# A change to a kernel

A Trainium2 kernel in raw Bass. Each change is traced through the code before it is run; then its result is given, and at the end why.

## The inputs

From the reference program:

~~~python
D_MODEL = 1024
BATCH = 1
SEQ = 256
DEPTH = 2
N_A_LAYERS = DEPTH // 2
N_B_LAYERS = DEPTH - N_A_LAYERS
N_DENSE = (DEPTH + 1) // 2
N_MOE = DEPTH // 2
D_RNN = D_MODEL
RNN_BLOCKS = 8
RNN_BLOCK_W = D_RNN // RNN_BLOCKS
CONV_W = 4
LRU_C = 8.0
HEAD_DIM = 64
N_Q_HEADS = D_MODEL // HEAD_DIM
N_KV_HEADS = 4
GROUP = N_Q_HEADS // N_KV_HEADS
WINDOW = 128
BLOCK = 128
ROPE_THETA = 10000.0
D_FF = 3 * D_MODEL
N_EXPERTS = 8
TOP_K = 2
D_FF_EXPERT = 7 * D_MODEL // 2
EPS = 1e-6
F32 = jnp.float32
kernel_name = "hybrid_rglru_yoco_swa_sink_moe"
~~~

The reference program's inputs, by name, type and shape:

~~~text
x: float32 [1, 256, 1024]
c: float32 [1, 1024]
positions: int32 [1, 256]
ada_w: float32 [2, 1024, 6144]
ada_b: float32 [2, 6144]
mix_norm: float32 [2, 1024]
ffn_norm: float32 [2, 1024]
a_w_in: float32 [1, 1024, 2048]
a_conv_w: float32 [1, 4, 1024]
a_conv_b: float32 [1, 1024]
a_gx_w: float32 [1, 8, 128, 128]
a_gx_b: float32 [1, 1024]
a_ga_w: float32 [1, 8, 128, 128]
a_ga_b: float32 [1, 1024]
a_lambda: float32 [1, 1024]
a_w_out: float32 [1, 1024, 1024]
kv_norm: float32 [1024]
kv_ada_w: float32 [1024, 2048]
kv_ada_b: float32 [2048]
w_kv: float32 [1024, 512]
k_norm: float32 [64]
b_w_q: float32 [1, 1024, 1024]
b_q_norm: float32 [1, 64]
b_sinks: float32 [1, 16]
b_w_o: float32 [1, 1024, 1024]
f_w_gu: float32 [1, 1024, 6144]
f_w_down: float32 [1, 3072, 1024]
m_router: float32 [1, 1024, 8]
m_w_gu: float32 [1, 8, 1024, 7168]
m_w_down: float32 [1, 8, 3584, 1024]
~~~

## The kernel

This version passes the check below. Parts that the changes do not touch are left out, as marked.

~~~python
import math
from contextlib import ExitStack
import concourse.bass as bass
from concourse import mybir
F32 = mybir.dt.float32
I32 = mybir.dt.int32
F32R = mybir.dt.float32r
BF16 = mybir.dt.bfloat16
ALU = mybir.AluOpType
ACT = mybir.ActivationFunctionType
AX = mybir.AxisListType
P = 128
D = 1024
SEQ = 256
KC = D // P
NB = SEQ // P
D_FF = 3 * D
FE = 7 * D // 2
E = 8
HD = 64
NH = D // HD
# ... lines 22 to 24 left out
CAP = 96
NBLK = -(-SEQ // CAP)
# ... lines 27 to 29 left out
UC = 512
PAIRS_DENSE = D_FF // (2 * P)
TB = 32
TBLKS = CAP // TB
SW = FE // 2
SUPERS = FE // SW
ROWS = SW // P
SEG = SW // 4
# ... lines 38 to 43 stand in the diff
SLOT_RANK = (0, 3, 4, 1, 5, 6, 2)
FEW = 3
CAP_FEW = 64
BLOCKS = [TBLKS] + [2 if r < FEW else TBLKS for r in SLOT_RANK]
ROW_PICK = 4
# ... lines 49 to 51 left out
class Signal:
    def __init__(self, sem):
        self.sem, self.n = sem, 0
    def up(self, ins):
        ins.then_inc(self.sem, 1)
        self.n += 1
def build(nc, x, c, positions, inv_freq, ada_w, ada_b, mix_norm, ffn_norm, a_w_in, a_conv_w, a_conv_b,
          a_gx_w, a_gx_b, a_ga_w, a_ga_b, a_lambda, a_w_out, kv_norm, kv_ada_w, kv_ada_b, w_kv,
          k_norm, b_w_q, b_q_norm, b_sinks, b_w_o, f_w_gu, f_w_down, m_router, m_w_gu, m_w_down, out):
    ctx = ExitStack()
    with ctx:
        def sb(name, shape, dt=F32):
            return ctx.enter_context(nc.sbuf_tensor(name, shape, dt))
        def sem(name):
            return ctx.enter_context(nc.semaphore(name))
        ring_all = sb("ring", [P, RING * SLOT])
        ring = [ring_all[:, i * SLOT:(i + 1) * SLOT] for i in range(RING)]
        xT = sb("xT", [P, KC, SEQ])
        A = sb("A", [P, KC, SEQ])
# ... lines 71 to 80 left out
        ones = sb("ones", [P, P])
        mean_w = sb("mean_w", [P, P])
        before = sb("before", [P, P], BF16)
        ones_b = sb("ones_b", [P, P], BF16)
        mask = sb("mask", [P, 3 * P])
        iota = sb("iota", [P, NBLK * CAP])
# ... lines 87 to 99 left out
        sinks = sb("sinks", [P, NH])
        half_pi = sb("half_pi", [P, 1])
        ssq = sb("ssq", [P, 2, 8])
        mx = sb("mx", [P, NH, 2])
        nm = sb("nm", [P, NH, 2])
        sm = sb("sm", [P, NH, 2])
        es = sb("es", [P, NH, 2])
        rt_w = sb("rt_w", [P, KC, E])
        rt = sb("rt", [P, 12, NB, E + 1])
        rts = sb("rts", [P, 8, NB])
# ... lines 110 to 116 left out
        bank = [psum[:, i, :] for i in range(8)]
        with ExitStack() as region:
            def shared(name, shape, dt=F32):
                return region.enter_context(nc.sbuf_tensor(name, shape, dt))
            H = shared("H", [P, KC, SEQ])
            G = shared("G", [P, KC, SEQ])
            B = shared("B", [P, KC, SEQ])
            C = shared("C", [P, KC, SEQ])
            Dd = shared("Dd", [P, KC, SEQ])
            dup = shared("dup", [P, 1024])
            spare = shared("spare", [P, 1024])
            rtmp = shared("rtmp", [P, UC])
            kT = shared("kT", [P, NKV, SEQ])
            vt = shared("vt", [P, NB, NKV * HD])
            sqb = shared("sqb", [P, 2, UC])
            qw = shared("qw", [P, 2, UC])
        with ExitStack() as region:
            dhi = shared("dhi", [P, WB, 1024], F32R)
            fh = shared("fh", [P, KC, SEQ], F32R)
            fl = shared("fl", [P, KC, SEQ], F32R)
            dlo = shared("dlo", [P, WB, 1024], F32R)
            gh = shared("gh", [P, 2, 2, SEQ], F32R)
            gl = shared("gl", [P, 2, 2, SEQ], F32R)
        with ExitStack() as region:
            xe = shared("xe", [P, 2, KC, CAP])
            sg = shared("sg", [P, 3, SEG])
            hs = shared("hs", [P, 3, SEG])
            hT = shared("hT", [P, 2, ROWS, CAP])
            y = shared("y", [P, D])
            acc = shared("acc", [P, NB, D])
            unshared = shared("unshared", [P, 256])
            late_acc = shared("late_acc", [P, 2, UC])
# ... lines 149 to 154 stand in the diff
            turned = shared("turned", [P, SEQ], F32R)
            y_hi = shared("y_hi", [P, D], F32R)
        ada_acc = lambda v: (sqb if v % 4 < 2 else qw)[:, v % 2, :]
        cpad = dup[:, 0:32 * KC].rearrange("p (k m) -> p k m", k=KC)
        cpad_late = spare[:, 768:1024].rearrange("p (k m) -> p k m", k=KC)
        iota_i = rtmp[:, 0:NBLK * CAP].bitcast(I32)
# ... lines 161 to 168 left out
        htok = A[:, :, :].rearrange("p k n -> p (k n)").rearrange("p (b n) -> p b n", b=NB)
# ... lines 170 to 174 left out
        row_ms, row_rms, row_rstd = mx[:, 0, :], mx[:, 1, :], mx[:, 2, :]
        g2row = xT[:, 0:4, :].rearrange("p k n -> p (k n)")
        orow = xT[:, 4:8, :].rearrange("p k n -> p (k n)")
        sel = mask[:, 0:NB * CAP].rearrange("p (b n) -> p b n", b=NB)
        selg = rms[:, 0:NB * CAP].rearrange("p (b n) -> p b n", b=NB)
        selT = rstd[0:CAP, :]
# ... lines 181 to 187 left out
        CB = P
        CB_FFN, CB_KVN, CB_CONVW, CB_CONVB, CB_GXB, CB_GAB, CB_LAM, CB_C = (
            CB, CB + 16, CB + 24, CB + 56, CB + 64, CB + 72, CB + 80, CB + 88)
        NB_ROWS = 96
        par_in = sem("par_in")
# ... lines 193 to 198 stand in the diff
        cols_ready = sem("cols_ready")
        x_tp = sem("x_tp")
        xb_full = sem("xb_full")
        gate_full = sem("gate_full")
        gate_free = sem("gate_free")
# ... lines 204 to 259 left out
        pv_mm = sem("pv_mm")
# ... lines 261 to 268 left out
        rt_a = sem("rt_a")
        rt_d = sem("rt_d")
# ... lines 271 to 273 left out
        ms_ready = sem("ms_ready")
        root_done = sem("root_done")
        rstd_ready = sem("rstd_ready")
        ht_done = sem("ht_done")
# ... lines 278 to 284 stand in the diff
        add_mm = sem("add_mm")
        added = sem("added")
        cpad_ready = sem("cpad_ready")
        late_mm = sem("late_mm")
        late_done = sem("late_done")
        g2_bias_in = sem("g2_bias_in")
        g2_mm = sem("g2_mm")
        g2_done = sem("g2_done")
# ... lines 293 to 295 left out
        y_ready = sem("y_ready")
# ... lines 297 to 305 left out
        unit_used = sem("unit_used")
        silu_ready = sem("silu_ready")
# ... lines 308 to 314 left out
        def moe_part(gu, down, kind, t, c):
            if kind == "d":
                rows_of = down[SW * t:SW * t + SW, :].rearrange("(p i) n -> p (i n)", p=P)
                return rows_of[:, SW * c:SW * c + SW]
            c0 = SW * t + (FE if kind == "u" else 0)
            return gu[c * P:(c + 1) * P, c0:c0 + SW]
        def job_raw(slot):
            return ring_all[:, SW * slot:SW * slot + SW]
        def job_pair(gu, down, kind, t, c, i):
            at = SW * (i % JOB_SLOTS)
            dst = ring_all[:, at:at + 2 * SW]
            if kind == "d":
                rows_of = down[SW * t:SW * t + SW, :].rearrange("(p i) n -> p (i n)", p=P)
                return dst, rows_of[:, SW * c:SW * c + 2 * SW]
            c0 = SW * t + (FE if kind == "u" else 0)
            return (dst.rearrange("p (k n) -> p k n", k=2),
                    gu[c * P:(c + 2) * P, c0:c0 + SW].rearrange("(k p) n -> p k n", p=P))
# ... lines 332 to 425 left out
        for t in range(PAIRS_DENSE):
            unit(("gu", t), gate_up_of(f_w_gu[0], D_FF, t), (dlo_ready, dense_steps.index((t, 3)) + 1))
            if t % 2:
                unit(("down", t // 2), down_of(f_w_down[0], t // 2), (dlo_ready, dense_steps.index((t, 5)) + 1))
# ... lines 430 to 439 left out
        U0 = len(units)
        full_at, sofar = [], [0] * RING
        for u in range(U0):
            s = (u - U0) % RING
# ... lines 444 to 461 stand in the diff
            return [last_use[U0 - RING + s] for s in range(first, last + 1)]
        acc_tasks = 6
        ACC_FREE_AT = {T: T // 2 + 1 for T in range(6)}
        def after(eng, sem, v):
# ... lines 466 to 469 left out
        def more_jobs(eng, job, **how):
# ... lines 471 to 473 left out
            with eng.If(most > CAP):
                with eng.Fori(0, E) as e:
                    n = eng.value_load(cnt_i[0:1, bass.ds(e, 1)], min_val=0, max_val=SEQ)
                    with eng.If(n > CAP):
                        for b in range(1, NBLK):
                            j = eng.snap(reg, min_val=E, max_val=E * NBLK)
                            job(j, e, b, **how)
                            eng.reg_add(reg, reg, 1)
        def dense_raw(t, part):
# ... lines 483 to 490 stand in the diff
        y_banks = psum[:, 6:8, :].rearrange("p b n -> p (b n)")
        listed = rank[:, 2, :, :]
        pieces = [(n, i) for i in range(2) for n in range(NB)]
        picked = lambda e, k: psum[:, 3 + k // 4, (k % 4) * CAP:(k % 4) * CAP + TB * BLOCKS[e]]
# ... lines 495 to 501 left out
        xrow_bank = lambda n, half: bank[((3, 1), (4, 5))[n][half]]
# ... lines 503 to 516 left out
        def _(sp):
            sp.dma_start(xin[:, 0:NB, :], x[0].rearrange("(b p) n -> p b n", p=P)).then_inc(x_in, 16)
            for dst, r, src in rows[:ROWS_ON_SP]:
                v = src.rearrange("(r n) -> r n", n=P)
                sp.dma_start(dst[r:r + v.shape[0], :], v).then_inc(par_in, 16)
            for u, parts in enumerate(units):
                s = full_at[u][0]
                if u >= RING:
                    sp.wait_ge(*last_use[u - RING])
                for dst, src in parts:
                    sp.dma_start(dst(ring[s]), src).then_inc(ring_full[s], 16)
                if u == RING - 1:
                    with nc.allow_non_contiguous_dma(reason="256 positions, one per partition"):
                        sp.dma_start(pos_i[:, :], positions[0].rearrange("(b p) -> p b", p=P)).then_inc(misc_in, 16)
                    sp.dma_start(inv_bc[:, :], inv_freq.to_broadcast([P, HD // 2])).then_inc(misc_in, 16)
                    sp.dma_start(kg[:, :], k_norm[None, :].to_broadcast([P, HD])).then_inc(misc_in, 16)
                    sp.dma_start(qg[:, :], b_q_norm.to_broadcast([P, HD])).then_inc(misc_in, 16)
                    sp.dma_start(sinks[:, :], b_sinks.to_broadcast([P, NH])).then_inc(misc_in, 16)
                    sp.dma_start(rt_w[:, :, :], m_router[0].rearrange("(k p) e -> p k e", p=P)).then_inc(misc_in, 16)
            taken = {FIRST: (m_w_gu[0][FIRST], m_w_down[0][FIRST])}
            def weights_of(e):
                if e not in taken:
                    if e == 1:
                        sp.wait_ge(order_ready, 1)
                    at = sp.value_load(order_i[0:1, e - 1:e], min_val=0, max_val=E - 1)
                    taken[e] = (m_w_gu[0][bass.ds(at, 1)].rearrange("o r n -> (o r) n"),
                                m_w_down[0][bass.ds(at, 1)].rearrange("o r n -> (o r) n"))
                return taken[e]
            for s, (kind, e, t) in enumerate(moe_sets):
                for c in range(PER_SET):
# ... lines 547 to 553 stand in the diff
                sp.dma_start(out[0][n * P:(n + 1) * P, cols_of_i], acc[:, n, cols_of_i]).then_inc(out_set, 16)
            sp.wait_ge(out_set, 16 * len(pieces))
            def job(j, e, blk=0):
                gu = m_w_gu[0][bass.ds(e, 1)].rearrange("o r n -> (o r) n")
                down = m_w_down[0][bass.ds(e, 1)].rearrange("o r n -> (o r) n")
                for s, (kind, _, t) in enumerate(job_sets):
                    for c in range(0, PER_SET, 2):
                        i = PER_SET * s + c
                        sp.wait_ge(unit_used, j * UNITS + (i - JOB_SLOTS + 2))
                        dst, src = job_pair(gu, down, kind, t, c, i)
                        sp.dma_start(dst, src).then_inc(unit_full[i % JOB_SLOTS], 16)
                for n in range(NB):
                    rows_n = out[0][n * P:(n + 1) * P, :]
                    if n:
                        sp.wait_ge(orow_out, j * 32 + (16 * n - 32 * E))
                    sp.dma_start(orow[:, :], rows_n).then_inc(orow_in, 16)
                    sp.wait_ge(orow_done, j * 4 + (2 * n + 2 - 4 * E))
                    sp.dma_start(rows_n, orow[:, :]).then_inc(orow_out, 16)
            sp.wait_ge(cnt_ready, 1)
            more_jobs(sp, job)
        @block.gpsimd
        def _(pool):
            made = Signal(consts)
# ... lines 577 to 581 left out
            do(nc.gpsimd.memset(ones[:, :], 1.0))
            do(nc.gpsimd.memset(mean_w[:, :], 1.0 / D))
            do(nc.gpsimd.memset(cpad[:, :, :], 0.0))
            do(nc.gpsimd.affine_select(out=ident[:, :], in_=ones[:, :], compare_op=ALU.is_equal, fill=0.0, base=0,
                                       pattern=[[-1, P]], channel_multiplier=1))
            do(nc.gpsimd.affine_select(out=sums[:, :], in_=ones[:, :], compare_op=ALU.is_gt, fill=0.0, base=0,
                                       pattern=[[1, P]], channel_multiplier=-1))
            do(nc.gpsimd.tensor_copy(before[:, :], sums[:, :]))
            do(nc.gpsimd.tensor_copy(ones_b[:, :], ones[:, :]))
# ... lines 591 to 595 left out
            do(nc.gpsimd.iota(iota_i[:, :], pattern=[[1, NBLK * CAP]], base=0, channel_multiplier=0))
# ... lines 597 to 601 left out
            for e in range(E):
                for n in range(NB):
                    nc.gpsimd.tensor_scalar(pick[:, n, e, :], iota[:, 0:CAP], listed[:, n, e:e + 1], None,
                                            ALU.is_equal).then_inc(pick_ready, 1)
        @block.scalar
        def _(act):
            step = Signal(act_step)
            def then(ins, signal=None):
                s = signal or step
                s.up(ins)
                act.wait_ge(s.sem, s.n)
# ... lines 613 to 661 left out
            def ada_copy(v):
# ... lines 663 to 665 left out
                nc.scalar.activation(sums[:, :], bank[2 + v % 2][:, 0:P], ACT.Copy).then_inc(ada_rowed, 1)
# ... lines 667 to 708 left out
            def dense_hi(n):
                t, part = dense_steps[n]
                if part == 0 or (part == 4 and t % 2 == 0):
                    slot, at = full_at[name_of[("gu", t) if part == 0 else ("down", t // 2)]]
                    act.wait_ge(ring_full[slot], at)
# ... lines 714 to 717 left out
                nc.scalar.activation(dhi[:, n % WB, :], dense_raw(t, part), ACT.Copy).then_inc(dhi_ready, 1)
# ... lines 719 to 721 left out
            for k in range(KC):
                act.wait_ge(fx_ready, k + 1)
                nc.scalar.activation(fh[:, k, :], A[:, k, :], ACT.Copy).then_inc(fh_ready, 1)
            for n, (t, part) in enumerate(dense_steps):
# ... lines 726 to 731 left out
                if (part == 0 and t) or (m == PAIRS_DENSE - 1 and part == 4):
                    act.wait_ge(dense_used, dense_steps.index((m, 3)) + 1)
# ... lines 734 to 736 left out
                if (part == 1 and t) or (m == PAIRS_DENSE - 1 and part == 4):
                    act.wait_ge(hid_done, m + 1)
                    nc.scalar.activation(gh[:, m % 2, :, :], silu[:, :, :], ACT.Copy).then_inc(gh_ready, 1)
# ... lines 740 to 778 left out
            ex, pt = Signal(exp_done), Signal(pT_evac)
            def exps(p):
                act.wait_ge(nm_done, p + 1)
                for j in range(2):
                    h = 2 * p + j
                    nc.scalar.activation(Pb[p % 3][:, j, 0:P], Pb[p % 3][:, j, 0:P], ACT.Exp, bias=nm[:, h, 0:1],
                                         accum_out=sm[:, h, 0:1])
                    nc.scalar.activation(Pb[p % 3][:, j, P:3 * P], Pb[p % 3][:, j, P:3 * P], ACT.Exp,
                                         bias=nm[:, h, 1:2], accum_out=sm[:, h, 1:2])
                act.wait_ge(es_set, p + 1)
                then(nc.scalar.activation(es[:, 2 * p:2 * p + 2, :], es[:, 2 * p:2 * p + 2, :], ACT.Exp), ex)
            def copy_p(p):
                act.wait_ge(pT_mm, p + 1)
                if p >= 2:
                    act.wait_ge(pv_mm, p - 1)
                then(nc.scalar.activation(PT[:, 2 * (p % 2):2 * (p % 2) + 2, :], psum[:, 4:6, 0:3 * P], ACT.Copy), pt)
            exps(0)
            copy_T(4)
            for p in range(NH // 2):
                if p + 1 < NH // 2:
                    exps(p + 1)
                if p == 1:
                    for at, v in enumerate((27, 26)):
                        act.wait_ge(late_mm, at + 1)
                        nc.scalar.activation(late_acc[:, v - 26, :], late_bank(v)[:, :], ACT.Copy).then_inc(late_done, 1)
# ... lines 804 to 810 left out
            xsq = Signal(xsq_done)
            for half in range(2):
                act.wait_ge(xrow_tp, half + 1)
                for n in range(NB):
                    then(nc.scalar.activation(squared, xrow_bank(n, half)[:, :], ACT.Square,
                                              accum_out=row_sq[:, n, half:half + 1]), xsq)
            act.wait_ge(ms_ready, 1)
            then(nc.scalar.activation(row_rms, row_ms, ACT.Sqrt, scale=1.0 / D, bias=eps[:, 0:1]), Signal(root_done))
            act.wait_ge(rstd_ready, 1)
            ht = Signal(ht_done)
            for half in range(2):
# ... lines 822 to 833 stand in the diff
                    for k in range(4 * i, 4 * i + 4):
                        ins = nc.scalar.activation(xe[:, 0, k, :], bank[6 + i][:, (k % 4) * CAP:(k % 4 + 1) * CAP],
                                                   ACT.Identity, scale=aff[:, 32 + k:33 + k], bias=mod[:, 88 + k:89 + k])
                    ins.then_inc(xe_ready, 1)
            def scale_rows(e):
                act.wait_ge(rows_mm, e)
                for k in range(KC):
                    ins = nc.scalar.activation(xe[:, e % 2, k, 0:TB * BLOCKS[e]], picked(e, k), ACT.Identity,
# ... lines 842 to 850 stand in the diff
                    half = slice(512 * i, 512 * i + 512)
                    act.wait_ge(y_ready, 2 * e + i + 1)
                    nc.scalar.activation(y_hi[0:n, half], y[0:n, half], ACT.Copy).then_inc(y_hi_ready, 1)
            def g2_bias():
                act.dma_start(g2row[:, :], ada_b[1][None, 5 * D:6 * D].to_broadcast([P, D])).then_inc(g2_bias_in, 16)
            def silu_few(q, g_end):
                act.wait_ge(unit_used, g_end)
                after(act, hs_ready, q)
                nc.scalar.activation(sg[:, 0:2, :], gate_banks[:, 0:2, 0:SEG], ACT.Silu).then_inc(silu_ready, 1)
            def silu_of(q, g_end):
                act.wait_ge(unit_used, g_end)
                after(act, hs_ready, q)
                nc.scalar.activation(sg[:, :, :], gate_banks[:, :, 0:SEG], ACT.Silu).then_inc(silu_ready, 1)
            def last_quarter(b, signal):
                return nc.scalar.activation(y[TB * b:TB * b + TB, 768:1024], y_banks[96:128, 256 * b:256 * b + 256],
                                            ACT.Copy).then_inc(signal, 1)
            def y_out(e):
                act.wait_ge(unit_used, used_up_to(moe_sets, "d", e, SUPERS - 1))
                after(act, add_mm, len(pieces) * e)
                if not three[e]:
                    nc.scalar.activation(y[0:CAP_FEW, 512:1024], y_banks[CAP_FEW:P, 0:512], ACT.Copy).then_inc(y_moved, 1)
                    return
# ... lines 873 to 878 stand in the diff
                    continue
                if t == SUPERS - 1 and e:
                    copy_turned(e - 1)
                    if e + 1 < E:
                        scale_rows(e + 1)
                    y_out(e - 1)
                    y_high(e - 1)
                (silu_of if three[e] else silu_few)(SUPERS * e + t, PER_SET * (s + 1))
                if t == SUPERS - 1 and e == 0:
# ... lines 888 to 894 stand in the diff
                    if kind == "g":
                        silu_of(j * SUPERS + t, j * UNITS + PER_SET * (s + 1))
                act.wait_ge(unit_used, j * UNITS + UNITS)
                nc.scalar.activation(y[0:CAP, 0:768], y_banks[0:CAP, 0:768], ACT.Copy).then_inc(y_plain, 1)
# ... lines 899 to 901 left out
                nc.scalar.activation(selT, bank[7][0:CAP, 0:SEQ], ACT.Copy).then_inc(selT_ready, 1)
# ... lines 903 to 905 left out
        def _(dve):
            step = Signal(dve_step)
            v_ = nc.vector
            def then(ins, signal=None):
                s = signal or step
                s.up(ins)
                dve.wait_ge(s.sem, s.n)
            dve.wait_ge(par_tp, 1)
            then(v_.tensor_copy(cols[:, 0:P + NB_ROWS], bank[5][:, 0:P + NB_ROWS]), Signal(cols_ready))
            xs = Signal(x_new)
# ... lines 916 to 919 left out
            ad, mr, rw = Signal(ada_done), Signal(mod_ready), Signal(router_w)
# ... lines 921 to 925 left out
            asum = Signal(ada_sum)
# ... lines 927 to 929 left out
            def ada_chunk(v, k):
                slot, at = full_at[name_of[("ada", v)]]
                w = ring[slot][:, 0:KC * UC].rearrange("p (k n) -> p k n", k=KC)[:, k, :]
                if k == 0:
                    if v >= 4:
                        dve.wait_ge(ada_mm, v - 3)
                    dve.wait_ge(ring_full[slot], at)
# ... lines 937 to 1005 left out
            def conv(k):
                half = side_bank(k // 2)[:, SEQ * (k % 2):SEQ * (k % 2) + SEQ]
# ... lines 1008 to 1191 left out
            def copy_o(p):
                dve.wait_ge(pv_mm, p + 1)
# ... lines 1194 to 1231 left out
            then(v_.tensor_tensor(mskb[:, :].rearrange("p (b e) -> p b e", b=NB), R(2), R(5), ALU.add),
                 Signal(mask_ready))
            then(v_.tensor_tensor(msk, R(2), R(5), ALU.add))
            then(v_.tensor_tensor(col(3), col(1), col(0), ALU.subtract), Signal(rt_d))
# ... lines 1236 to 1238 left out
            def counts_and_gates():
                then(v_.tensor_copy(counts, pos_bank[:, NB * E:NB * E + E]), Signal(counts_read))
                dve.wait_ge(rt_a, 1)
# ... lines 1242 to 1247 left out
            def select(g, e, blk):
                after(dve, xg_mm, g * 2)
                for n in range(NB):
                    ins = v_.tensor_scalar(sel[:, n, :], iota[:, blk * CAP:(blk + 1) * CAP],
# ... lines 1252 to 1254 left out
            def product(q, u_end):
                dve.wait_ge(unit_used, u_end)
                dve.wait_ge(silu_ready, q + 1)
                after(dve, hT_ready, q)
                v_.tensor_tensor(hs[:, :, :], sg[:, :, :], up_banks[:, :, 0:SEG], ALU.mult).then_inc(hs_ready, 1)
            def product_few(q, u_end):
                dve.wait_ge(unit_used, u_end)
                dve.wait_ge(silu_ready, q + 1)
                after(dve, hT_ready, q)
                v_.tensor_tensor(hs[:, 0:2, :], sg[:, 0:2, :], up_banks[:, 0:2, 0:SEG], ALU.mult).then_inc(hs_ready, 1)
            def turn_hidden(t, q):
                dve.wait_ge(hs_ready, q + 1)
                for g in range(4):
                    for j in range(TBLKS):
                        rows_, seg = (j, g) if g < TBLKS else (g, j)
                        ins = v_.transpose(hT[32 * g:32 * g + 32, t % 2, :, TB * j:TB * j + TB],
                                           hs[TB * rows_:TB * rows_ + TB, seg, :].rearrange("p (s i) -> p i s", i=ROWS))
                ins.then_inc(hT_ready, 1)
            def turn_few(t, q):
                dve.wait_ge(hs_ready, q + 1)
                for g in range(4):
                    for j in range(2):
                        r0 = CAP_FEW * (g // 2) + TB * j
                        ins = v_.transpose(hT[32 * g:32 * g + 32, t % 2, :, TB * j:TB * j + TB],
                                           hs[r0:r0 + TB, g % 2, :].rearrange("p (s i) -> p i s", i=ROWS))
                ins.then_inc(hT_ready, 1)
            def g2_out():
                dve.wait_ge(g2_mm, 1)
# ... lines 1283 to 1289 stand in the diff
                then(v_.tensor_scalar(of(1), msk, -float(SEQ), float(SEQ), ALU.mult, ALU.add))
                then(v_.tensor_tensor(of(0), of(1), pos, ALU.add))
            def orders():
                every = lambda ap: ap[:, None, :].to_broadcast([P, SORTED, SORTED])
# ... lines 1294 to 1299 left out
                then(v_.tensor_scalar(key[:, 1:E], place, float(FEW), float(CAP - CAP_FEW), ALU.is_lt, ALU.mult))
# ... lines 1301 to 1303 left out
                then(v_.tensor_reduce(rts[:, 7, 0:1], counts, AX.X, ALU.max))
                then(v_.tensor_copy(cnt_i[:, E:E + 1], rts[:, 7, 0:1]))
                then(v_.tensor_copy(cnt_i[:, 0:E], counts), Signal(cnt_ready))
# ... lines 1307 to 1309 left out
                then(v_.tensor_copy(order_i, place), Signal(order_ready))
# ... lines 1311 to 1316 left out
                then(v_.tensor_copy(listed[:, :, 0], rank[:, 0, :, 0]), Signal(rank_ready))
            def y_scale(e):
                dve.wait_ge(unit_used, used_up_to(moe_sets, "d", e, SUPERS - 1))
                after(dve, add_mm, len(pieces) * e)
                n, c = (CAP, 768) if three[e] else (CAP_FEW, 512)
                v_.tensor_tensor(y[0:n, 0:c], y_banks[0:n, 0:c], g2row[0:n, 0:c], ALU.mult).then_inc(y_ready, 1)
                dve.wait_ge(y_moved, y_moves[e + 1])
                v_.tensor_tensor(y[0:n, c:1024], y[0:n, c:1024], g2row[0:n, c:1024], ALU.mult).then_inc(y_ready, 1)
            def y_low(e):
                n = TB * BLOCKS[e]
                for i in range(2):
                    half = slice(512 * i, 512 * i + 512)
                    dve.wait_ge(y_hi_ready, 2 * e + i + 1)
                    v_.tensor_tensor(y_lo[0:n, half], y[0:n, half], y_hi[0:n, half].bitcast(F32),
# ... lines 1331 to 1337 stand in the diff
                    v_.scalar_tensor_tensor(out=part, in0=bank[3 + p][:, :], scalar=tg[:, n, e:e + 1], in1=part,
                                            op0=ALU.mult, op1=ALU.add).then_inc(added, 1)
            select(0, 0, 0)
            counts_and_gates()
# ... lines 1342 to 1349 stand in the diff
                elif kind == "u":
# ... lines 1351 to 1358 stand in the diff
                    add_rows(e - 1)
            def job(j, e, blk=0):
                select(j + (1 - E), e, blk)
                for b in range(NB):
                    ins = v_.tensor_scalar(selg[:, b, :], iota[:, blk * CAP:(blk + 1) * CAP],
# ... lines 1364 to 1366 left out
                for s, (kind, _, t) in enumerate(job_sets):
                    if kind == "u":
                        product(j * SUPERS + t, j * UNITS + PER_SET * (s + 1))
                        turn_hidden(t, j * SUPERS + t)
                for n in range(NB):
                    dve.wait_ge(orow_in, j * 32 + (16 * (n + 1) - 32 * E))
                    for i in range(2):
                        dve.wait_ge(back_mm, j * 4 + (2 * n + i + 1 - 4 * E))
                        half = slice(512 * i, 512 * i + 512)
                        then_x(v_.tensor_tensor(back, bank[(2, 3, 6, 7)[2 * n + i]][:, :], g2row[:, half], ALU.mult),
                               j * 4 + (2 * n + i + 1 - 4 * E))
                        v_.tensor_tensor(orow[:, half], orow[:, half], back, ALU.add).then_inc(orow_done, 1)
                        dve.wait_ge(orow_done, j * 4 + (2 * n + i + 1 - 4 * E))
                dve.wait_ge(orow_out, j * 32 + (32 - 32 * E))
            def then_x(ins, at):
                ins.then_inc(orow_mul, 1)
                dve.wait_ge(orow_mul, at)
            more_jobs(dve, job)
        @block.tensor
        def _(pe):
            mm = nc.tensor.matmul
            def transposed(dst, src, i=ident):
                return nc.tensor.transpose(dst, src, i)
            half_ones = ones[:, :].bitcast(BF16)[:, None, :].to_broadcast([P, 2, 2 * P])
            def keep_clock(b, times):
                for _ in range(times):
                    mm(b, ident[:, :].bitcast(BF16)[:, 0:P], half_ones, start=True, stop=True)
# ... lines 1394 to 1405 left out
            def arrived(name):
                s, at = full_at[name_of[name]]
                pe.wait_ge(ring_full[s], at)
# ... lines 1409 to 1548 left out
            for n, (t, part) in enumerate(dense_steps):
# ... lines 1550 to 1554 left out
                if part < 4:
                    for a in range(2):
# ... lines 1557 to 1559 left out
                        for c in range(4):
                            half, i = c // 2, c % 2
# ... lines 1562 to 1606 left out
            def scores(p):
                if p:
                    pe.wait_ge(sc_evac, p)
                pe.wait_ge(qkT_done, 4 if p < NH // 4 else 6)
# ... lines 1611 to 1628 left out
            def values(p):
# ... lines 1630 to 1642 left out
                last.then_inc(pv_mm, 1)
# ... lines 1644 to 1702 left out
            values(NH // 2 - 1)
            pe.wait_ge(sc_evac, NH // 2)
# ... lines 1705 to 1709 left out
            for i in range(4):
                pe.wait_ge(x_new, 12 + i + 1)
                for k in (2 * i, 2 * i + 1):
                    for n in range(NB):
                        last = transposed(xrow_bank(n, k // 4)[:, (k % 4) * P:(k % 4 + 1) * P],
# ... lines 1715 to 1718 left out
            for k in range(KC):
                for n in range(NB):
                    last = mm(bank[0][:, n * E:(n + 1) * E], xT[:, k, n * P:(n + 1) * P], rt_aff[:, k, :],
# ... lines 1722 to 1725 left out
            mm(pos_bank[:, 0:E], before[:, :], mskb[:, 0:E], start=True, stop=True)
            mm(pos_bank[:, E:2 * E], before[:, :], mskb[:, E:2 * E], start=True, stop=False)
            mm(pos_bank[:, E:2 * E], ones_b[:, :], mskb[:, 0:E], start=False, stop=True)
            mm(pos_bank[:, 2 * E:3 * E], ones_b[:, :], mskb[:, 0:E], start=True, stop=False)
            mm(pos_bank[:, 2 * E:3 * E], ones_b[:, :], mskb[:, E:2 * E], start=False, stop=True).then_inc(pos_mm, 1)
            keep_clock(bank[2][:, :], 3)
            pe.wait_ge(ht_done, 4)
            def gather(g):
                pe.wait_ge(sel_ready, g + 1)
                for k in range(KC):
                    for n in range(NB):
                        last = mm(bank[6 + k // 4][:, (k % 4) * CAP:(k % 4 + 1) * CAP],
                                  htok[:, n, k * P:(k + 1) * P], sel[:, n, :], start=n == 0, stop=n == NB - 1)
                    if k % 4 == 3:
# ... lines 1740 to 1747 stand in the diff
                pe.wait_ge(pick_ready, NB * E)
                for n in range(NB):
                    last = transposed(bank[5][0:rows_of, n * P:(n + 1) * P], pick[:, n, e, 0:rows_of], ident[:, :])
                last.then_inc(turn_mm, 1)
            def add_rows_of(e):
                rows_of = TB * BLOCKS[e]
                pe.wait_ge(turn_set, e + 1)
# ... lines 1755 to 1760 stand in the diff
                    mm(bank[3 + p][:, :], who, y_hi[0:rows_of, half], start=True, stop=False)
                    mm(bank[3 + p][:, :], who, y_lo[0:rows_of, half], start=False,
                       stop=True).then_inc(add_mm, 1)
            def pick_rows(e):
                pe.wait_ge(pick_ready, NB * (e + 1))
                for k in range(KC):
                    for n in range(NB):
                        last = mm(picked(e, k), htok[:, n, k * P:(k + 1) * P], pick[:, n, e, 0:TB * BLOCKS[e]],
                                  start=n == 0, stop=n == NB - 1)
                last.then_inc(rows_mm, 1)
            def in_step(banks, b, k, w, few=False):
                first, last = k == 0, k == KC - 1
                block = lambda n: xe[:, b, k, TB * n:TB * n + TB]
                for seg in range(2 if few else TBLKS):
                    for g in range(4):
                        if few:
                            n, c0 = g % 2, SEG * (2 * (g // 2) + seg)
                        else:
                            n, c0 = (g, SEG * seg) if g < TBLKS else (seg, SEG * g)
                        ins = mm(banks[TB * g:TB * g + TB, seg, 0:SEG], block(n), w[:, c0:c0 + SEG], start=first,
                                 stop=last, skip_group_check=True)
                return ins
            def y_pieces(few):
                if few:
# ... lines 1785 to 1787 left out
            def down_step(t, i, raw, few=False):
                begins, last = t == 0 and i == 0, t == SUPERS - 1 and i == ROWS - 1
                for g, o0, n, b, c0 in y_pieces(few):
                    q0 = (D * i + c0) // 256
                    whole = n == 256 or q0 // 7 == (q0 + 1) // 7
                    for part in range(1 if whole else 2):
                        size = n if whole else 256
                        at = D * i + c0 + 256 * part
                        ins = mm(y_banks[TB * g:TB * g + TB, o0 + 256 * part:o0 + 256 * part + size],
                                 hT[:, t % 2, i, TB * b:TB * b + TB], raw(at // SW)[:, at % SW:at % SW + size],
                                 start=begins and part == 0 and o0 in (0, 512), stop=last, skip_group_check=True)
# ... lines 1799 to 1812 stand in the diff
                    after(pe, hs_ready, q)
                    if e and t == SUPERS - 1:
# ... lines 1815 to 1830 stand in the diff
                            if q + 1 < SUPERS * E:
# ... lines 1832 to 1837 stand in the diff
                for k in range(KC):
                    arrive(n0 + k)
# ... lines 1840 to 1848 stand in the diff
                def arrive(i):
                    if i % 2 == 0:
                        pe.wait_ge(unit_full[i % JOB_SLOTS], j * per_job + job_full(i % JOB_SLOTS, i))
                gather(j + (1 - E))
                for s, (kind, _, t) in enumerate(job_sets):
                    n0 = PER_SET * s
                    if kind == "g":
                        if t == 0:
                            pe.wait_ge(xe_ready, 2 * j + (4 - 2 * E))
                        pe.wait_ge(silu_ready, j * SUPERS + t)
                    elif kind == "u":
                        pe.wait_ge(hs_ready, j * SUPERS + t)
                    else:
                        pe.wait_ge(hT_ready, j * SUPERS + (t + 1))
                    if kind == "d":
                        for i in range(ROWS):
                            for c in range(-(-4 * i // 7), (4 * i + 3) // 7 + 1):
                                arrive(n0 + c)
                            last = down_step(t, i, lambda c: job_raw((n0 + c) % JOB_SLOTS))
                            if (4 * i + 4) // 7 > 4 * i // 7:
                                last.then_inc(unit_used, 1)
                        continue
                    for k in range(KC):
                        arrive(n0 + k)
                        banks = gate_banks if kind == "g" else up_banks
                        in_step(banks, 0, k, job_raw((n0 + k) % JOB_SLOTS)).then_inc(unit_used, 1)
                pe.wait_ge(y_plain, j * 4 + (4 - 4 * E))
                pe.wait_ge(selg_ready, j + (1 - E))
                for b in range(NB):
                    last = transposed(bank[7][0:CAP, b * P:(b + 1) * P], selg[:, b, :], ident[:, :])
                last.then_inc(selT_mm, 1)
                pe.wait_ge(selT_ready, j + (1 - E))
                for n in range(NB):
                    for i in range(2):
                        mm(bank[(2, 3, 6, 7)[2 * n + i]][:, :], selT[:, n * P:(n + 1) * P],
                           y[0:CAP, 512 * i:512 * i + 512], start=True, stop=True).then_inc(back_mm, 1)
# ... lines 1885 to 1905 left out
~~~

## The check

Each version is built for the chip and then run in the instruction-level simulator with its race detector on. The run must end, and the outputs must be finite and agree with the reference within bounds. A version can fail by a data race, a semaphore race, a deadlock, NaN or inf, wrong values, a read of memory that it has not written, or a refusal by the build. The simulator fills memory that was never written with NaN and refuses most reads of bytes that still belong to an earlier tile.

## Change 1, to the kernel above

~~~diff
--- before.py
+++ after.py
@@ -38,6 +38,7 @@
 PER_SET = 8
 UNITS = 3 * SUPERS * PER_SET
 SLOTS = 18
+ONCE = (13, 14)
 JOB_SLOTS = 16
 FIRST = 0
 SORTED = E - 1
@@ -149,6 +150,9 @@
             ring_more = shared("ring_more", [P, 2 * SW])
             pick = shared("pick", [P, NB, E, CAP])
         with ExitStack() as region:
+            shared("ahead_of_once", [P, 2 * KC * CAP + 6 * SEG + ROWS * CAP])
+            ring_once = shared("ring_once", [P, 2 * SW])
+        with ExitStack() as region:
             shared("ahead_of_y", [P, 2 * KC * CAP + 6 * SEG + 2 * ROWS * CAP])
             y_lo = shared("y_lo", [P, D], F32R)
             shared("ahead_of_turned", [P, NB * D])
@@ -193,6 +197,7 @@
         x_in = sem("x_in")
         misc_in = sem("misc_in")
         ring_full = [sem(f"ring_full{i}") for i in range(RING)]
+        once_full = [sem(f"once_full{i}") for i in range(len(ONCE))]
         unit_full = [sem(f"unit_full{i}") for i in range(SLOTS)]
         consts = sem("consts")
         par_tp = sem("par_tp")
@@ -278,7 +283,7 @@
         rank_ready = sem("rank_ready")
         pick_ready = sem("pick_ready")
         xrow_tp = sem("xrow_tp")
-        xrow_done = sem("xrow_done")
+        rows_begun = sem("rows_begun")
         out_set = sem("out_set")
         turn_mm = sem("turn_mm")
         turn_set = sem("turn_set")
@@ -444,18 +449,25 @@
             sofar[s] += 16 * len(units[u])
             full_at.append((s, sofar[s]))
         assert PER_SET * len(job_sets) == UNITS and UNITS % JOB_SLOTS == 0 and len(moe_sets) == E * len(job_sets)
-        def unit_at(n):
-            return 16 * (n // SLOTS + 1)
+        def turn_of(n):
+            return n if n < ONCE[0] else n - len(ONCE)
+        def unit_full_at(n):
+            if n in ONCE:
+                return once_full[ONCE.index(n)], 16
+            return unit_full[turn_of(n) % SLOTS], 16 * (turn_of(n) // SLOTS + 1)
         three = [b == TBLKS for b in BLOCKS]
         y_moves = [sum(TBLKS if m else 1 for m in three[:e]) for e in range(E + 1)]
         per_job = 16 * UNITS // JOB_SLOTS
         def job_full(slot, i):
-            return 16 * -(-(E * UNITS - slot) // SLOTS) - E * per_job + 16 * (i // JOB_SLOTS + 1)
+            return 16 * -(-(E * UNITS - len(ONCE) - slot) // SLOTS) - E * per_job + 16 * (i // JOB_SLOTS + 1)
         moe_place = [*range(11), 16, 17, *range(11, 16)]
         def slot_free(n):
-            if n >= SLOTS:
-                return [(unit_used, n - SLOTS + 1)]
-            at = moe_place[n]
+            if n in ONCE:
+                return [(pv_mm, NH // 2)]
+            before_it = turn_of(n) - SLOTS
+            if before_it >= 0:
+                return [(unit_used, before_it + 1 + (len(ONCE) if before_it >= ONCE[0] else 0))]
+            at = moe_place[turn_of(n)]
             if at >= 16:
                 return [(pv_mm, NH // 2)]
             first, last = SW * at // SLOT, (SW * at + SW - 1) // SLOT
@@ -483,8 +495,11 @@
             row = part if part < 4 else 2 * (t % 2) + part - 4
             s = full_at[name_of[("gu", t) if part < 4 else ("down", t // 2)]][0]
             return ring[s][:, 1024 * row:1024 * (row + 1)]
-        def moe_raw(slot):
-            at = moe_place[slot]
+        def moe_raw(n):
+            if n in ONCE:
+                at = ONCE.index(n)
+                return ring_once[:, SW * at:SW * at + SW]
+            at = moe_place[turn_of(n) % SLOTS]
             return ring_all[:, SW * at:SW * at + SW] if at < 16 else ring_more[:, SW * (at - 16):SW * (at - 15)]
         late_bank = lambda v: bank[0 if v == 26 else 7]
         gate_banks, up_banks = psum[:, 0:3, :], psum[:, 3:6, :]
@@ -547,7 +562,7 @@
                     n = PER_SET * s + c
                     for free in slot_free(n):
                         sp.wait_ge(*free)
-                    sp.dma_start(moe_raw(n % SLOTS), moe_part(*weights_of(e), kind, t, c)).then_inc(unit_full[n % SLOTS], 16)
+                    sp.dma_start(moe_raw(n), moe_part(*weights_of(e), kind, t, c)).then_inc(unit_full_at(n)[0], 16)
             for p, (n, i) in enumerate(pieces):
                 cols_of_i = slice(512 * i, 512 * i + 512)
                 sp.wait_ge(added, len(pieces) * (E - 1) + p + 1)
@@ -822,12 +837,6 @@
                 for n in range(NB):
                     then(nc.scalar.activation(htok[:, n, 512 * half:512 * half + 512], xrow_bank(n, half)[:, :],
                                               ACT.Identity, scale=row_rstd[:, n:n + 1]), ht)
-            for n in range(NB):
-                for half in (1, 0):
-                    nc.scalar.activation(acc[:, n, 512 * half:512 * half + 512], xrow_bank(n, half)[:, :],
-                                         ACT.Copy).then_inc(xrow_done, 1)
-            act.wait_ge(rt_d, 1)
-            then(nc.scalar.activation(rts[:, 4, :], rts[:, 3, :], ACT.Exp), Signal(rt_a))
             def take(first):
                 for i in range(2):
                     act.wait_ge(xg_mm, first + i)
@@ -842,9 +851,9 @@
                                                scale=aff[:, 32 + k:33 + k], bias=mod[:, 88 + k:89 + k])
                 ins.then_inc(xe_scaled, 1)
             def copy_turned(e):
-                n = TB * BLOCKS[e]
+                n, to = TB * BLOCKS[e], turned if e < E - 1 else selT
                 act.wait_ge(turn_mm, e + 1)
-                nc.scalar.activation(turned[0:n, :], bank[5][0:n, 0:SEQ], ACT.Copy).then_inc(turn_set, 1)
+                nc.scalar.activation(to[0:n, :], bank[5][0:n, 0:SEQ], ACT.Copy).then_inc(turn_set, 1)
             def y_high(e):
                 n = TB * BLOCKS[e]
                 for i in range(2):
@@ -873,6 +882,8 @@
                 for b in range(TBLKS):
                     last_quarter(b, y_moved)
             take(1)
+            act.wait_ge(rt_d, 1)
+            then(nc.scalar.activation(rts[:, 4, :], rts[:, 3, :], ACT.Exp), Signal(rt_a))
             g2_bias()
             for s, (kind, e, t) in enumerate(moe_sets):
                 if kind != "g":
@@ -888,7 +899,6 @@
                     scale_rows(1)
             copy_turned(E - 1)
             y_out(E - 1)
-            y_high(E - 1)
             def job(j, e, blk=0):
                 take(j * 2 + (3 - 2 * E))
                 for s, (kind, _, t) in enumerate(job_sets):
@@ -1283,7 +1293,7 @@
                 dve.wait_ge(g2_bias_in, 16)
                 for i in range(2):
                     half = g2row[:, 512 * i:512 * i + 512]
-                    v_.scalar_tensor_tensor(out=half, in0=bank[6 + i][:, :], scalar=1.0, in1=half,
+                    v_.scalar_tensor_tensor(out=half, in0=bank[i][:, :], scalar=1.0, in1=half,
                                             op0=ALU.add, op1=ALU.add).then_inc(g2_done, 1)
             def ranks():
                 of = lambda i: rank[:, i, :, :]
@@ -1331,7 +1341,10 @@
                                      ALU.subtract).then_inc(y_lo_ready, 1)
             def add_rows(e):
                 if e == 0:
-                    dve.wait_ge(xrow_done, 2 * NB)
+                    for n in range(NB):
+                        v_.tensor_scalar(acc[:, n, :], htok[:, n, :], row_rms[:, n:n + 1], None,
+                                         ALU.mult).then_inc(rows_begun, 1)
+                    dve.wait_ge(rows_begun, NB)
                 for p, (n, i) in enumerate(pieces):
                     dve.wait_ge(add_mm, len(pieces) * e + p + 1)
                     part = acc[:, n, 512 * i:512 * i + 512]
@@ -1342,8 +1355,6 @@
             ranks()
             orders()
             for s, (kind, e, t) in enumerate(moe_sets):
-                if s == 3:
-                    g2_out()
                 if kind == "u" and three[e]:
                     product(SUPERS * e + t, PER_SET * (s + 1))
                     turn_hidden(t, SUPERS * e + t)
@@ -1351,8 +1362,11 @@
                     product_few(SUPERS * e + t, PER_SET * (s + 1))
                     turn_few(t, SUPERS * e + t)
                 elif kind == "d" and t == SUPERS - 1:
+                    if e == 0:
+                        g2_out()
                     y_scale(e)
-                    y_low(e)
+                    if e < E - 1:
+                        y_low(e)
                     if e == E - 1:
                         add_rows(e)
                 elif kind == "g" and t == SUPERS - 1 and e:
@@ -1740,8 +1754,9 @@
                         last.then_inc(xg_mm, 1)
             def g2_rows():
                 pe.wait_ge(late_done, 2)
+                pe.wait_ge(silu_ready, SUPERS + 1)
                 for i in range(2):
-                    last = mm(bank[6 + i][:, :], ones[:, :], late_acc[:, i, :], start=True, stop=True)
+                    last = mm(bank[i][:, :], ones[:, :], late_acc[:, i, :], start=True, stop=True)
                 last.then_inc(g2_mm, 1)
             def turn_pick(e):
                 rows_of = TB * BLOCKS[e]
@@ -1755,6 +1770,12 @@
                 if e + 2 < E:
                     pe.wait_ge(xe_scaled, e + 2)
                 for p, (n, i) in enumerate(pieces):
+                    if e == E - 1:
+                        if n == 0:
+                            pe.wait_ge(y_ready, 2 * e + i + 1)
+                        mm(bank[3 + p][:, :], selT[0:rows_of, n * P:(n + 1) * P],
+                           y[0:rows_of, 512 * i:512 * i + 512], start=True, stop=True).then_inc(add_mm, 1)
+                        continue
                     if n == 0:
                         pe.wait_ge(y_lo_ready, 2 * e + i + 1)
                     who, half = turned[0:rows_of, n * P:(n + 1) * P], slice(512 * i, 512 * i + 512)
@@ -1799,14 +1820,15 @@
                 return ins
             gather(0)
             def arrive(n):
-                pe.wait_ge(unit_full[n % SLOTS], unit_at(n))
+                pe.wait_ge(*unit_full_at(n))
             for s, (kind, e, t) in enumerate(moe_sets):
                 q, n0, few = SUPERS * e + t, PER_SET * s, not three[e]
                 if kind == "g":
                     after(pe, silu_ready, q)
+                    if q == SUPERS + 1:
+                        pe.wait_ge(g2_done, 2)
                     if t == 0 and e == 0:
                         pe.wait_ge(counts_read, 1)
-                        pe.wait_ge(xrow_done, 2 * NB)
                     elif t == 0:
                         pe.wait_ge(xe_scaled, e)
                 elif kind == "u":
@@ -1815,16 +1837,14 @@
                         pe.wait_ge(added, len(pieces) * e)
                 else:
                     pe.wait_ge(hT_ready, q + 1)
-                    if q == 0:
-                        pe.wait_ge(g2_done, 2)
-                    elif t == 0:
+                    if t == 0 and e:
                         pe.wait_ge(y_ready, 2 * e)
                         pe.wait_ge(added, len(pieces) * e)
                 if kind == "d":
                     for i in range(ROWS):
                         for c in range(-(-4 * i // 7), (4 * i + 3) // 7 + 1):
                             arrive(n0 + c)
-                        last = down_step(t, i, lambda c: moe_raw((n0 + c) % SLOTS), few)
+                        last = down_step(t, i, lambda c: moe_raw(n0 + c), few)
                         if (4 * i + 4) // 7 > 4 * i // 7:
                             last.then_inc(unit_used, 1)
                         if i == ROW_PICK and (t or e == 0):
@@ -1832,6 +1852,8 @@
                                 pe.wait_ge(hs_ready, q + 2)
                             if t:
                                 turn_pick(e)
+                            if t and e == 0:
+                                g2_rows()
                             if e + t + 1 < E:
                                 pick_rows(e + t + 1)
                     continue
@@ -1840,9 +1862,7 @@
                     if s == 0 and k % 4 == 0:
                         pe.wait_ge(xe_ready, 1 + k // 4)
                     banks = gate_banks if kind == "g" else up_banks
-                    in_step(banks, e % 2, k, moe_raw((n0 + k) % SLOTS), few).then_inc(unit_used, 1)
-                    if s == 2 and k == 4:
-                        g2_rows()
+                    in_step(banks, e % 2, k, moe_raw(n0 + k), few).then_inc(unit_used, 1)
                     if kind == "g" and t == SUPERS - 1 and e and k == ADD_STEP:
                         add_rows_of(e - 1)
             def job(j, e, blk=0):
~~~

### Trace

1. Hunks in order.
   - ONCE = (13, 14) is added.
   - `ring_once` [P, 3584] overlays the third region.
   - Semaphores `once_full` are added; `xrow_done` becomes `rows_begun`.
   - Unit numbering changes: `turn_of`, `unit_full_at`, `job_full`, `slot_free`, `moe_raw`.
   - The SP unit loads use them.
   - ACT loses the four copies into `acc`, and the `rt_a` Exp moves behind `take(1)`.
   - `copy_turned` writes `selT` for the last expert, and `y_high(E - 1)` is dropped.
   - `g2_out` reads banks 0 and 1, not 6 and 7, and moves from s == 3 to just before `y_scale(0)`.
   - `add_rows(0)` builds `acc` from `htok` times `row_rms`.
   - `y_low` is skipped for the last expert.
   - PE `g2_rows` goes to banks 0 and 1 inside the last down set of expert 0, and the `g2_done` wait moves to the gate set with q == 3.
   - `add_rows_of(7)` uses `selT` and plain `y`.

2. Constants: FE = 3584, SW = 1792, SUPERS = 2, ROWS = 14, SEG = 448, PER_SET = 8, UNITS = 48. The order of `moe_sets` is not printed. The waits `hs_ready, q + 2` inside down sets and `y_out(e - 1)` inside gate set (e, 1) fit g00 u00 g01 u01 d00 g10 u10 d01 g11 u11 d10 and so on.

3. Unit numbering. `turn_of`(12) = 12, (15) = 13, (19) = 17, (20) = 18. Unit 20 has `before_it` = 0 and waits `unit_used` 1. Turn 30 (unit 32) has `before_it` = 12 and waits 13. Turn 31 (unit 33) has `before_it` = 13, which belongs to unit 15, and waits 13 + 1 + 2 = 16, correct. The unit count on slot 17 starts with unit 19 at 16. For `job_full`, 384 - 2 = 382 loads over 18 slots give ceil((382 - slot)/18): slots 0 to 3 get 22, the rest 21. This closes.

4. `ring_once` overlay. The pad is 1536 + 2688 + 1344 = 5568 words, which skips xe, sg, hs and hT[0]. The 3584 words then cover hT[1] (1344), y (1024) and the first 1216 words of acc.
   - Could hT[1] be written before units 13 and 14 are read? They belong to u00. `turn_hidden(1, 1)` follows `product` with `unit_used` at least 32 under the inferred order, so both reads are done.
   - y and acc are written later still. The removal of the early `acc` copies matters here, since acc is now first written in `add_rows(0)`.
   - The bytes' earlier owners, in the B, C and Dd range, are covered by `pv_mm` 8. Whether a later reader of those tensors exists is in lines left out.

5. `acc` start. `htok` is x times `row_rstd`, and multiplying by `row_rms` restores x up to rounding. The scalar `row_rms[:, n:n + 1]` is a legal [P, 1] operand, and `dve.wait_ge(rows_begun, NB)` stands before the in-place adds read `acc`. That wait is on the same engine's own writes, so the author orders DVE read-after-write explicitly.

6. The `g2_rows` banks. At d01 (q = 1) the PE waits `silu_ready` 3, so the Silu for q = 2 has read banks 0 to 2. Next gate set g11 has q = 3 and waits `g2_done` 2 before overwriting banks 0 and 1. DVE reaches `g2_out` after the q = 2 product and turn, which need only g10 and u10. No wait cycle: `g2_mm` needs `late_done`, `silu_ready` and PE progress, none of which needs `g2_out`.

7. `g2row` after `g2_out`. DVE now runs, back to back at d01:
   - `v_.scalar_tensor_tensor(out=half, ...).then_inc(g2_done, 1)` for halves 0 and 1 of `g2row`;
   - `y_scale(0)`: `dve.wait_ge(unit_used, used_up_to(...))`, then `after(dve, add_mm, 0)`, then `v_.tensor_tensor(y[0:n, 0:c], y_banks..., g2row[0:n, 0:c], ALU.mult)`.
   
   With BLOCKS[0] = 3, n = 96 and c = 768, so this reads all of half 0 and columns 512 to 767 of half 1. Does any wait order that read behind the writes? `g2_out` ends with the increment; `def ranks()` follows at once. `y_scale` does not wait on `g2_done`.

8. Could the order come indirectly? `unit_used` is raised by the PE in d01. After `g2_rows` the PE continues rows 5 to 13 without waiting on `g2_done`; that wait stands only in g11. So reaching the full d01 count does not imply that `g2row` was written. `add_mm` at 0 orders nothing. `y_moved` guards only the second multiply, and `y_out(0)` on ACT shows no wait on `g2_done` either. In the old code the PE waited `g2_done` 2 before d00, so the later `unit_used` carried the order to DVE. The change removes that wait (`if q == 0`).

9. Is program order on DVE enough? The Trainium skill's VectorE page says the DRAIN does not make a same-engine read-after-write safe: without a semaphore, the next op was measured to read stale data. The kernel agrees in style: `then`, the `hs_ready` wait before the turns, `orow_done` in `job`. The write of half 1 and the read of its columns 512 to 767 are neighbouring DVE instructions with no completion wait between them, so the access is unordered on every schedule.

10. Remaining places. `add_rows_of(7)` waits `y_ready` 15 and 16 and reads `selT` after `turn_set` 8. Both operands are fp32, a matching pair. The first `y_ready` increment covers columns 0 to 767, enough for piece i = 0. `y_low(7)` and `y_high(7)` are dropped together, so no wait is left without its increments. The moved Exp still precedes the ACT loop, and DVE waits `rt_a` in `counts_and_gates`; `take(1)` needs only `gather(0)`, whose `sel_ready` comes from the earlier `select`. This closes.

11. Weighing. Numbering, overlay timing, bank reuse and the final expert's path close on printed lines, apart from unseen owners of the overlay. The unordered `g2row` write and read on DVE from steps 7 to 9 is certain whatever the timing, and a race detector should meet it at the first `y_scale`. The forecast is a data race.

Verdict before the run: it fails with a data race (chance of passing: 9 in 100).

### Result

The version failed with a data race.

~~~text
RaceCondition: Single-core race (core 0)
READ(xT) without proper synchronization with prior op WRITE(xT) which is DVE instruction #733, but this READ is only synchronized with DVE instructions through #724.
Prior Instruction I-5473 : DVE TensorScalarPtr wait:S[g2_bias_in]>=16 out=[dt.float32@xT_set:[[2048, 128], [1, 512]]] in=[dt.float32@psum_set:[[4096, 128], [1, 512]], 1, dt.float32@xT_set:[[2048, 128], [1, 512]]] op0=AluOpType.add reverse0=False op1=AluOpType.add reverse1=False apply_transpose=False is_tensor_scalar_addr=False is_scalar_tensor_tensor=True is_tensor_tensor_scan=False negate_second_output=False  update:S[g2_done]++1
Current Instruction I-5476 : DVE TensorTensor wait:S[unit_used]>=64 out=[dt.float32@y_set:[[1024, 96], [1, 768]]] in=[dt.float32@psum_set+3072:[[4096, 96], [1, 768]], dt.float32@xT_set:[[2048, 96], [1, 768]]] op=AluOpType.mult  update:S[y_ready]++1
~~~

## Trying a fix

Steps 7 to 9 found it. I-5473 (DVE #733) is the half 0 write in `g2_out`; I-5476 is the first multiply of `y_scale(0)`, ordered only through #724. Its `unit_used` 64 does not imply `g2_done`. DVE must wait for both writes.

~~~diff
--- before.py
+++ after.py
@@ -1296,4 +1296,5 @@
                     v_.scalar_tensor_tensor(out=half, in0=bank[i][:, :], scalar=1.0, in1=half,
                                             op0=ALU.add, op1=ALU.add).then_inc(g2_done, 1)
+                dve.wait_ge(g2_done, 2)
             def ranks():
                 of = lambda i: rank[:, i, :, :]
~~~

`g2_out` raises `g2_done` twice, so a wait for 2 after its loop covers both halves before either multiply of `y_scale(0)`. Both increments precede the wait on DVE, so no cycle arises, and the PE wait keeps its count. No space is added. What remains is a second fault that the stop hid: an unseen owner under `ring_once`, or a late user of `selT`. The printed orders for `acc`, `y` and the banks hold, so a pass is likely. Chance of passing: 86 in 100.

The patched version passed the check.

The pass confirms that waiting for `g2_done` 2 orders both writes of `g2row` before `y_scale(0)`, and that the forecast's unseen owners of `ring_once` and late users of `selT` raise no fault in the simulator; the patched version was not run on a chip. The patch cures the fault and keeps the whole change. DVE gives up only starting the multiplies before the writes complete, which they need anyway.

## Why change 1 failed

The checker does not count DVE program order as ordering, and the Trainium skill's VectorE page agrees that the DRAIN does not make a same-engine read-after-write safe. Before the change PE waited for `g2_done` 2 before the first down set, so later `unit_used` counts carried the order. Harm on a chip is unclear: nothing orders the access, but PE's remaining `down_step` rows likely outlast both writes.

The trace in hindsight. The trace's forecast was right by the true cause. Steps 7 to 9 decided it. The message names the first half's write, while step 9 stressed the second; step 7 had listed both.

Step 10 is false where it says "The first `y_ready` increment covers columns 0 to 767". SLOT_RANK ends in 2, below FEW = 3, so BLOCKS[7] = 2 and c = 512: columns 0 to 511. Piece i = 0 is still covered.

Step 6 also slips where it says that the Silu for q = 2 has read "banks 0 to 2". That is expert 1, with BLOCKS[1] = 2, so `silu_few` reads `gate_banks[:, 0:2, 0:SEG]`, banks 0 and 1. Those are the two that `g2_rows` reuses, so its conclusion stands.

Step 2's order was inferred, and `unit_used` 64 fits it. The left-out owners of the overlay in step 4 did not stop the patched version, which passed.

To carry over. When a change moves a write or removes a wait that had carried its completion, check that a wait still orders each reader after the write. It may be a wait on the write's own semaphore or a chain of waits through another engine. Program order on the Vector engine does not replace it.
